# A change to a kernel

A Trainium2 kernel in raw Bass. Each change is traced through the code before it is run; then its result is given, and at the end why.

## The inputs

From the reference program:

~~~python
D_MODEL = 1024
BATCH = 1
SEQ = 1024
DEPTH = 1
HEAD_DIM = 64
SWA_HEADS = 8
SWA_KV_HEADS = 2
SWA_WINDOW = 128
DSA_HEADS = 8
DSA_KV_RANK = 128
IDX_HEADS = 8
IDX_DIM = 64
IDX_TOPK_MAX = 256
DSA_QBLOCK = 128
REL_BUCKETS = 32
REL_MAX_DIST = 128
N_SELF_HEADS = SWA_HEADS + DSA_HEADS
MEM_LEN = 256
MEM_HEADS = 4
MEM_HEAD_DIM = D_MODEL // MEM_HEADS
D_FF = 4 * D_MODEL
DN_ALPHA = (2.0 * DEPTH) ** 0.25
DN_BETA = (8.0 * DEPTH) ** -0.25
LN_EPS = 1e-5
NEG_INF = -1e30
IN_SPLITS = (SWA_HEADS * HEAD_DIM,
             SWA_KV_HEADS * HEAD_DIM,
             SWA_KV_HEADS * HEAD_DIM,
             DSA_HEADS * HEAD_DIM,
             DSA_KV_RANK,
             IDX_HEADS * IDX_DIM,
             IDX_DIM,
             IDX_HEADS)
D_IN = sum(IN_SPLITS)
MIX_WIDTH = (SWA_HEADS + DSA_HEADS) * HEAD_DIM
GRID_W = 64
CTX_LEN = 256
N_MIXERS = 2
M_HEADS = 4
M_DV = D_MODEL // M_HEADS
M_DK = M_DV // 2
M_CHUNK = 128
F_GROUPS = 8
F_GROUP_DIM = D_MODEL // F_GROUPS
def setup_inputs(seed=0):
    out = dict(first_inputs(seed))
    for name, value in second_inputs(seed + 1).items():
        if name != "x":
            out[name + "_2"] = value
    return out
def setup_inputs(seed=0):
    import zlib
    import numpy as np
    out = dict(_drawn_inputs(seed))
    spreads = {}
    factors = {'b_in': 4.199,
     'swa_sinks': 22.079,
     'dsa_kv_norm_g': 6.282,
     'idx_k_ln_g': 5.163,
     'idx_k_ln_b': 8.0,
     'b_o': 2.748,
     'xa_bq': 52.223,
     'xa_bkv': 4.273,
     'xa_bo': 2.711,
     'b_up': 3.939,
     'b_down': 2.961,
     'ffn_conv_b_2': 7.803}
    for name, (base, spread) in spreads.items():
        noise = np.random.default_rng([zlib.crc32(name.encode()), seed]).standard_normal(out[name].shape)
        drawn = base * np.exp(spread * noise) if base else spread * noise
        out[name] = __import__('jax').numpy.asarray(drawn.astype(out[name].dtype))
    for name, factor in factors.items():
        out[name] = (out[name] * factor).astype(out[name].dtype)
    return out
~~~

## The kernel

This version passes the check below. Parts that the changes do not touch are left out, as marked.

~~~python
from contextlib import ExitStack
import numpy as np
import concourse.bass as bass
from concourse import mybir
F32 = mybir.dt.float32
F32R = mybir.dt.float32r
BF16 = mybir.dt.bfloat16
I32 = mybir.dt.int32
ALU = mybir.AluOpType
ACT = mybir.ActivationFunctionType
AX = mybir.AxisListType
P = 128
D = 1024
T = 1024
NT = T // P
KC = D // P
MEM = 256
DH = 64
NH = 8
# ... lines 20 to 35 left out
ADA_N = 6 * D // NT
MISC = 2 * P + DH + NH
COLS = {}
_at = 0
for _name, _n in (("qa", 4), ("qb", 4), ("iq", 4), ("ka", 1), ("xq", 8), ("xk", 8), ("mq", 4),
                  ("pre_mix", 8), ("pre_ffn", 8), ("m_norm", 8), ("sh1", 8), ("sc1", 8), ("sh2", 8), ("sc2", 8),
                  ("c", 16)):
    COLS[_name] = (_at, _at + _n)
    _at += _n
N_COLS = _at
def bases(*stages):
    at, out = 0, {}
    for name, n in stages:
        out[name] = at
        at += n
# ... lines 51 to 57 stand in the diff
           ("mv", 8), ("mk", 4), ("mout", 8), ("down2", 96))
ORDER = (1, 0, 7, 6, 5, 4, 3, 2)
FIRST = 2
A_SLOTS = [(n, i) for n in range(-1, NT + 1) for i in range(NH) if NH * n + i <= NH * NT + 2]
BITS = 32
FIRST_ROUNDS = (1,) * 8 + (2,) * 9 + (1,) * 6
PLACES = ("first", "out", "query0", "banded", "ix0", "ix1", "turned", "ada", "query1")
def picking(n):
    return 0 <= n < NT and ORDER[n] >= 2
ADA_SLOTS = sorted([(n, i) for n in (-1, 1) for i in (1, 3, 5, 7)] + [(n, i) for n in (0, 6) for i in range(NH)])
def pick_rounds(n, i):
    g = NH * n + i + NH
    if g < len(FIRST_ROUNDS):
        a = sum(FIRST_ROUNDS[:g])
        return FIRST, a, a + (FIRST_ROUNDS[g] + 1) // 2, a + FIRST_ROUNDS[g]
    m, r = (n + 2, 0) if i == NH - 1 else (n + 1, 4 * i + 4)
    return (m, r, r + 2, r + 4) if picking(m) else None
def shared_jobs(n, i):
# ... lines 76 to 88 left out
    if k > FIRST and picking(k):
# ... lines 90 to 117 left out
def build_program(nc, I, out):
    with ExitStack() as ctx:
# ... lines 120 to 128 left out
        mods_d = nc.dram_tensor("mods_scratch", (2, 6 * D), F32, kind="Internal").ap()
        bias_d = nc.dram_tensor("bias_scratch", (2 * NH, P, N_BIAS), F32, kind="Internal").ap()
        x_d = nc.dram_tensor("x_scratch", (P, NT * D), F32, kind="Internal").ap()
        XR, XR_r = sb_twice("x_rows", [P, NT, D])
# ... lines 133 to 136 left out
        ROW = sb("rows", [P, 3, D])
        R, R_r = sb_twice("region", [P, 15936])
        ident = sb("ident", [P, P])
        ident_h = sb("ident_half", [P, P], BF16)
        EX, EX_r = sb_twice("extra", [P, 4096])
# ... lines 142 to 151 left out
        def view(base, at, shape):
            n = int(np.prod(shape))
            v = base[:, at:at + n]
            if len(shape) == 1:
                return v
            if len(shape) == 2:
                return v.rearrange("p (a b) -> p a b", a=shape[0])
            return v.rearrange("p (a b c) -> p a b c", a=shape[0], b=shape[1])
# ... lines 160 to 164 left out
        XRf = XR[:, :, :].rearrange("p a b -> p (a b)")
# ... lines 166 to 174 left out
        SB = view(EX, 0, (NH, 2 * P))
        LG = view(R, 11840, (2, T))
        PT = view(R, 13888, (16, P))
        RL = view(EX, 2048, (2, T))
# ... lines 179 to 199 left out
        far = view(ROWf, 2120, (NH,))
        sink = view(ROWf, 2128, (NH,))
        mx = view(ROWf, 2136, (NH,))
        nm = view(ROWf, 2144, (NH,))
        den = view(ROWf, 2152, (NH,))
        sd = view(ROWf, 2160, (NH,))
        es = view(ROWf, 2168, (NH,))
        nmd = view(ROWf, 2248, (NH,))
        dend = view(ROWf, 2256, (NH,))
        iwt = view(ROWf, 2184, (NT, NH))
        hot = view(R, 15024, (2, N_BIAS))
        cx = sb("cond", [P, KC, 2])
        relb = view(R, 11840, (2 * NH,))
# ... lines 213 to 220 stand in the diff
        XPT = view(R, 10240, (2, 8 * P))
        vrow = view(R, 13312, (D,))
        upb = view(R, 14336, (2, 2))
        WBr_f = [w[:, :, :].rearrange("p a b -> p (a b)") for w in WB_r]
        WRAW = [view(w, 0, (4 * BW,)) for w in (WB0f, WB1f)]
        WLO = [view(w, 0, (4 * BW,)) for w in WBr_f]
        WHI = [view(w, 4 * BW, (4 * BW,)) for w in WBr_f]
        X_HI = XT_r
        X_LO1 = Q_r
        X_LO2 = [view(v, 0, (KC, BW)) for v in (EX_r[:, :], XR_r[:, :, :].rearrange("p a b -> p (a b)"))]
        H_HI = view(R_r, 0, (4, T))
        H_LO = view(R_r, 4096, (4, T))
        X_LO3 = view(R_r, 0, (KC, T))
        X_LO0 = [view(R_r, at + k * T, (T,)) for at, ks in ((0, 4), (8192, 4)) for k in range(ks)]
        Q_HI, Q_LO = X_HI, X_LO1
# ... lines 236 to 243 left out
        ctxR = view(R, 11392, (2, D))
        hcT = view(R, 2048, (KC, MEM))
# ... lines 246 to 251 left out
        MMc = view(R, 7200, (MEM,))
# ... lines 253 to 281 left out
        o_slots = [view(EX, DV * i, (DV,)) for i in range(16)] + [view(WB0f, 1024 + DV * i, (DV,)) for i in range(4)]
# ... lines 283 to 296 left out
        UU = view(R, 8192, (2, T))
        GG = view(R, 10240, (2, T))
        TC = view(R, 12288, (2, T))
# ... lines 300 to 302 left out
        def s(name):
            if name not in S:
                S[name] = sem(name)
            return S[name]
        f_ready, f_free, t_ready, t_free = s("f_ready"), s("f_free"), s("t_ready"), s("t_free")
# ... lines 308 to 338 left out
        half_block("qb", 0, FT["qb0a"] + 2)
        half_block("qb", 1, FT["qb0b"] + 2)
# ... lines 341 to 352 left out
        def mi_tile(t):
            return FT["mif"] + t if t < 4 else TT["misc"] + t - 4
        WO0 = len(blocks)
        def fine_blocks(w, sem_, at, tiles):
            for j in range(4):
                fine.append(len(blocks))
                block_of([cols_of(w, 256 * j, 256 * j + 256)], sem_, at + tiles * (j + 1))
# ... lines 360 to 371 left out
        half_blocks(I["w_o"][0], "wo")
        for name, w, a0, n, ds_, tiles in (("xk", "xa_wkv", 0, 2, f_ready, 4), ("xv", "xa_wkv", D, 2, t_ready, 2)):
# ... lines 374 to 377 left out
        fine_blocks(I["xa_wq"][0], f_ready, FT["xq"], 4)
# ... lines 379 to 421 left out
        def xt2_n(i):
            return FT["xt2"] + i + (0 if i < KC else 2)
        def first_up_n(q):
            return FT["xt2"] + KC + q + (0 if q < 2 else KC)
# ... lines 426 to 430 left out
        def loaded(b):
            return 16 * sum(len(p) for i, (p, _, _) in enumerate(blocks[:b + 1]) if i % 2 == b % 2)
# ... lines 433 to 436 left out
        def _(sp):
            for t in range(NT):
                sp.dma_start(XR[:, t, :], I["x"][0, t * P:t * P + P, :]).then_inc(s(f"x_tile{t}"), 16)
                if t == 1:
                    for i, v in enumerate((I["ln_emb_g"], I["ln_emb_b"])):
                        sp.dma_start(ROW[:, i, :], v.partition_broadcast(P)).then_inc(rows_in, 16)
            def load(b):
                if b >= 2:
                    sp.wait_ge(blocks[b - 2][1], blocks[b - 2][2])
                if b in fine:
                    for piece in blocks[b][0]:
                        a, z, src = piece if b < WO0 else (0, cut(WRAW[b % 2], b).shape[2], piece)
# ... lines 449 to 457 left out
            for b in range(WO0):
# ... lines 459 to 465 left out
                                     ).then_inc(s("vb_out"), 16)
            def mods_out(n):
                job = ("ada", 3 * n + 2)
                sp.wait_ge(u_free[U_BANK[job]], U_AT[job] + 1)
                dst = mods_d[:, ADA_N * n:ADA_N * n + ADA_N].rearrange("r (a q c) -> r a q c", a=3, q=4)
                for q in range(4):
                    sp.dma_start(dst[:, :, q, :], modr[32 * q:32 * q + 2, n % 2, :, :]).then_inc(s(f"mods_out{n % 2}"), 16)
            sp.wait_ge(f_ready, FT["qb0b"] + 2)
            for n in range(NT):
                for j in range(ADA_N // ADA_W * n, ADA_N // ADA_W * (n + 1)):
                    if j >= 2:
                        sp.wait_ge(u_ready, UJ[("ada", j - 2)] + 1)
                    sp.dma_start(adaw[:, j % 2], cols_of(I["ada_w_2"][0], ADA_W * j, ADA_W * j + ADA_W)).then_inc(s(f"ada_in{j % 2}"), 16)
# ... lines 479 to 484 stand in the diff
            for i, (row, part) in enumerate(((0, 0), (0, 1), (0, 3), (0, 4), (1, 0), (1, 1))):
                sp.dma_start(modc[:, i, :], mods_d[row, D * part:D * part + D].rearrange("(k p) -> p k", p=P),
                             allow_slow_non_contiguous=True).then_inc(s("modc_in"), 16)
# ... lines 488 to 495 stand in the diff
            sp.dma_start(ctxR, I["ctx_2"][0].rearrange("(t p) d -> p t d", p=P)).then_inc(s("ctx_in"), 16)
            sp.wait_ge(s("gw_zero"), 2)
            for gi in range(2):
                for d in range(2):
                    a = 3072 + 8 * d + 4 * gi
                    sp.dma_start(GW[:, :, 64 * gi + 32 * d:64 * gi + 32 * d + 4], cols_of(m_w, a, a + 4)).then_inc(s("gw_in"), 16)
                    sp.dma_start(gb[32 * d:32 * d + 4, gi:gi + 1], I["m_in_b_2"][0, a:a + 4].rearrange("(p c) -> p c", c=1)).then_inc(s("gw_in"), 16)
            load(XO0 + 2)
            load(XO0 + 3)
            sp.wait_ge(s("k_half"), HALVES[XO0 + 2])
            with sp.Fori(0, N_UP) as g:
                for j in range(2):
                    sp.wait_ge(t_ready, g * 16 + (TT["down"] - 8 + 8 * j))
# ... lines 509 to 517 left out
            for t in range(NT):
                sp.wait_ge(s("ln_done"), 3 * NT + t + 1)
                sp.dma_start(x_d[:, D * t:D * t + D], XR[:, t, :]).then_inc(s(f"x_tile{t}"), 16)
# ... lines 521 to 523 left out
            for j in range(4):
# ... lines 525 to 527 left out
                sp.dma_start(OB[j % 2], I["m_in_b_2"][0, 2048 + DV * j:2304 + DV * j].partition_broadcast(P)).then_inc(s(f"wo_in{j % 2}"), 16)
# ... lines 529 to 534 left out
            for h in range(2):
                sp.dma_start(XRf[:, 4 * D * h:4 * D * h + 4 * D], x_d[:, 4 * D * h:4 * D * h + 4 * D]).then_inc(s("x_back"), 16)
# ... lines 537 to 539 left out
            for t in range(NT // 2):
                sp.wait_ge(s("x_new"), t + 1)
                sp.dma_start(x_d[:, D * t:D * t + D], XR[:, t, :]).then_inc(s("x_out2"), 16)
# ... lines 543 to 577 left out
            sp.dma_start(XRf[:, 0:4 * D], x_d[:, 0:4 * D]).then_inc(s("x_back2"), 16)
            for t in range(NT):
                sp.wait_ge(s("x_new"), NT + t + 1)
                sp.dma_start(out[0, t * P:t * P + P, :], XR[:, t, :]).then_inc(s("out_done"), 16)
            sp.wait_ge(s("out_done"), 16 * NT)
        @block.tensor
        def _(pe):
# ... lines 585 to 592 left out
            def transposes(name, src, ready, ready_at, halves=range(2)):
                for h in halves:
                    pe.wait_ge(ready, ready_at(h))
                    for k in range(KC):
                        n = FT[name] + 8 * h + k
                        o = bank(n)
                        for j in range(4):
                            m = pe.transpose(o[:, j * P:j * P + P], src[:, 4 * h + j, k * P:k * P + P], ident[:, :])
                        m.then_inc(f_ready, 1)
            def gemm_f(name, n0, w, chunks, x=XT, halves=2, width=BW):
                n = n0
                for f in chunks:
                    for h in range(halves):
# ... lines 606 to 632 left out
            def product_t(name, b0, x_hi, x_lo, ready=None):
                for j in range(2):
                    for q in range(2):
                        b = b0 + 2 * j + q
                        pe.wait_ge(s("w_lo"), split_count(b))
                        w = W_DOWN[b % 2]
                        for t in range(NT):
                            n = out_tile(name, j, t)
                            if q == 0:
                                o = bank(n) if t < 4 else bank_t(n)
                                if j == 0 and ready:
                                    ready(t)
                            else:
                                o = PS[:, n % 4 if t < 4 else 4 + n % 4, :]
                            m = product(o, [(pair(x_hi, x_lo, every, 4 * q + k, slice(t * P, t * P + P)), pair(*w, every, k, every))
                                            for k in range(4)], first=(q == 0), last=(q == 1))
                            if q == 1:
                                m.then_inc(f_ready if t < 4 else t_ready, 1)
                        if q == 0:
                            m.then_inc(s("k_half"), 1)
# ... lines 653 to 662 left out
            def turn_x0(h):
                pe.wait_ge(s("ln_done"), 4 * h + 4)
                for k in range(KC):
                    o = bank(x0_tile(KC * h + k))
                    for j in range(4):
                        m = pe.transpose(o[:, j * P:j * P + P], XR[:, 4 * h + j, k * P:k * P + P], ident[:, :])
# ... lines 669 to 710 left out
                if q < 2:
                    m.then_inc(s("mi_half"), 1)
            for f in range(4):
                split_weights(QB0 + f // 2)
                column_tile(FT["qb1"] + f, QB0 + f // 2, f % 2, 1)
            for f in range(2):
                column_tile(FT["qb0a"] + f, QB0, f, 0)
            pe.wait_ge(s("ck_ready"), 2)
            for i, src in ((0, cR), (2, ikn)):
                for h in range(2):
                    o = bank(FT["ckT"] + i + h)
                    for j in range(4):
                        m = pe.transpose(o[:, j * P:j * P + P], src[:, 4 * h + j, :], ident[:, :])
# ... lines 724 to 730 stand in the diff
                if h >= 2:
                    pe.wait_ge(s("ix0_e"), h - 1)
                for c in range(2):
                    m = pe.matmul(PS[:, 2 * (h % 2) + c, 0:(b + 1) * P - BW * c if c else BW], lhsT=iqT[hp, h // 2, b * P:b * P + P],
                                  rhs=ikT[hp, BW * c:min(BW * c + BW, (b + 1) * P)], start=True, stop=True)
                m.then_inc(s("ix0_l"), 1)
            pe.wait_ge(t_free, TT["wo"])
            pe.wait_ge(s("attn_in"), 16 * 7)
            pe.wait_ge(s("cx_ready"), 1)
            def shared(job):
                b, at = U_BANK[job], U_AT[job]
                if at > 0:
                    pe.wait_ge(u_free[b], at)
                if b == 3 and at == 0:
                    pe.wait_ge(s("ix0_e"), NH)
                if b == 3 and at == U_EARLY[3]:
                    pe.wait_ge(s("d_e"), LATE_AT - 1)
# ... lines 748 to 795 left out
            def sparse_logits(g):
# ... lines 797 to 801 left out
                if g >= 2:
                    pe.wait_ge(s("d_e"), g - 1)
# ... lines 804 to 806 left out
                if picking(n):
                    pe.wait_ge(s("picked"), n - FIRST + 1)
                for a in range(0, L, BW):
                    z = min(L, a + BW)
                    o = PS[:, 2 * (g % 2) + a // BW, 0:z - a]
                    ins = pe.matmul(o, lhsT=QL[:, g % NH, :], rhs=cT[:, a:z], start=True, stop=not picking(n))
                    if picking(n):
# ... lines 814 to 842 left out
            for n, i in A_SLOTS:
                g, jobs = NH * n + i, shared_jobs(n, i)
                def job(place):
                    if place in jobs:
                        kinds[jobs[place][0]](*jobs[place][1:])
                if 0 <= g + 1 < NH * NT:
                    sparse_logits(g + 1)
                for place in ("first", "out", "query0", "banded"):
                    job(place)
                if 0 <= g - 1 < NH * NT:
                    sparse_transposes(g - 1)
                job("ix0")
                if 0 <= g - 2 < NH * NT:
                    sparse_values(g - 2)
                for place in ("ix1", "turned", "ada", "query1"):
# ... lines 858 to 877 stand in the diff
                    w = split_weights(XQ0 + j2)
                    for f in range(2):
                        for h in range(2):
                            o = bank(FT["xq"] + 4 * j2 + 2 * f + h)
                            product(o, [(pair(*w, every, k, slice(f * P, f * P + P)),
                                         (X_HI[:, k, h * BW:h * BW + BW], X_LO0[k][:, h * BW:h * BW + BW])) for k in range(KC)]
                                    ).then_inc(f_ready, 1)
            pe.wait_ge(f_free, FT["xq"] + 16)
            pe.wait_ge(t_free, TT["xo"])
            def memory_logits(i, heads):
                for h in heads:
                    for kk in range(2):
                        m = pe.matmul(PS[:, 2 * (i % 2) + h // 2, (h % 2) * MEM:(h % 2) * MEM + MEM],
# ... lines 891 to 920 left out
            product_t("xo", XO0, Q_HI, Q_LO)
# ... lines 922 to 942 left out
            def turn_half(h):
                pe.wait_ge(s("ln_done"), 2 * NT + 4 * h + 4)
                for k in range(KC):
                    o = bank(xt2_n(KC * h + k))
                    for j in range(4):
                        m = pe.transpose(o[:, j * P:j * P + P], XR[:, 4 * h + j, k * P:k * P + P], ident[:, :])
# ... lines 949 to 986 left out
            def gates(name, x, halves, width):
                for h in range(halves):
# ... lines 989 to 1071 left out
            gates("cg", hcT, 1, MEM)
            gemm_t(TT["ck"], weights(M0), x=hcT, tiles=2)
            transposes("xtm", XR, s("xr_norm"), lambda h: 4 * h + 4)
# ... lines 1075 to 1132 left out
            product_t("mout", MO0, X_HI, X_LO3)
# ... lines 1134 to 1204 left out
        def _(act):
# ... lines 1206 to 1211 left out
            def load_rows(*rows):
                for i, v in rows:
                    act.dma_start(ROW[:, i, :], v.partition_broadcast(P)).then_inc(rows_in, 16)
# ... lines 1215 to 1223 left out
            def empty_high(name, sem_, scale=lambda k: 1.0):
                for i in range(16):
                    n = FT[name] + i
                    act.wait_ge(f_ready, n + 1)
                    act.activation(X_HI[:, i % KC, BW * (i // KC):BW * (i // KC) + BW], PS[:, n % 4, :], ACT.Copy, scale=scale(i % KC)).then_inc(s(sem_), 1)
# ... lines 1229 to 1231 left out
            def layer_norm(i, beside=None):
                for t in range(NT + 1):
                    if t < NT:
                        tile_root(i, t)
                    if t >= 1:
                        act.wait_ge(s("ln_half"), NT * i + t)
                        act.activation(XR[:, t - 1, :], XR[:, t - 1, :], ACT.Copy, scale=rs[:, t - 1:t]).then_inc(s("ln_scaled"), 1)
                    if beside:
                        beside(t)
# ... lines 1241 to 1243 left out
            def empty(n, out_ap, bias=0.0, scale=1.0, width=BW, rows=P, func=ACT.Identity):
                act.wait_ge(f_ready, n + 1)
                act.activation(out_ap, PS[0:rows, n % 4, 0:width], func, bias=bias, scale=scale).then_inc(f_free, 1)
            def empty_xt(name, scale=None, bias=None):
                for h in range(2):
                    for k in range(KC):
                        o = XT[:, k, BW * h:BW * h + BW]
                        if scale is None:
                            empty(FT[name] + 8 * h + k, o)
                        else:
                            empty(FT[name] + 8 * h + k, o, bias=bias(k), scale=scale(k))
            for g in range(2):
                empty(FT["vb"] + g, vb[0:NH, g, :], width=N_BIAS, rows=NH)
# ... lines 1257 to 1265 left out
            layer_norm(0, first_columns)
            act.wait_ge(cols_in, 16)
            def column_out(n, name, dst, f, h):
                empty(n, dst[:, f, BW * h:BW * h + BW], bias=cols[:, COLS[name][0] + f:COLS[name][0] + f + 1])
# ... lines 1270 to 1275 left out
            act.wait_ge(s("ln_done"), NT)
            attn_in = s("attn_in")
            act.dma_start(mrow[:, 0:P], I["b_in"][0, 640:768].partition_broadcast(P)).then_inc(s("misc_in"), 16)
            act.dma_start(mrow[:, P:2 * P], I["b_in"][0, 1280:1408].partition_broadcast(P)).then_inc(s("misc_in"), 16)
            act.dma_start(mrow[:, 2 * P:MISC], I["b_in"][0, 1920:1992].partition_broadcast(P)).then_inc(s("misc_in"), 16)
            act.dma_start(kvg, I["dsa_kv_norm_g"][0].partition_broadcast(P)).then_inc(s("misc_in"), 16)
            act.dma_start(ikg[:, 0, :], I["idx_k_ln_g"][0].partition_broadcast(P)).then_inc(s("misc_in"), 16)
            act.dma_start(ikg[:, 1, :], I["idx_k_ln_b"][0].partition_broadcast(P)).then_inc(s("misc_in"), 16)
            act.dma_start(wuk, I["dsa_w_uk"][0].rearrange("h c d -> c h d")).then_inc(s("wuk_in"), 16)
            act.dma_start(wuv, I["dsa_w_uv"][0].rearrange("h c d -> c h d")).then_inc(attn_in, 16)
            act.dma_start(sink, I["swa_sinks"][0].partition_broadcast(P)).then_inc(attn_in, 16)
# ... lines 1287 to 1295 left out
            for h in range(2):
                a, z = BW * h, BW * h + BW
                empty(FT["ka"] + h, kaS[:, h, :], bias=cols[:, COLS["ka"][0]:COLS["ka"][1]])
# ... lines 1299 to 1304 left out
            empty(FT["ukT"], wukT.rearrange("p a b -> p (a b)"))
# ... lines 1306 to 1312 left out
            act.wait_ge(f_ready, FT["qb1"] + 4)
            for f in range(4):
                column_out(FT["qb1"] + f, "qb", Q[:, 4:8, :], f, 1)
# ... lines 1316 to 1323 left out
            for f in range(2):
                column_out(FT["qb0a"] + f, "qb", Q[:, 4:8, :], f, 0)
            for i, dst in ((0, cT), (2, ikT)):
                for h in range(2):
                    empty(FT["ckT"] + i + h, dst[:, BW * h:BW * h + BW])
            for f in range(2):
                column_out(FT["qb0b"] + f, "qb", Q[:, 4:8, :], 2 + f, 0)
# ... lines 1331 to 1337 left out
            def empty_shared(job):
# ... lines 1339 to 1350 left out
                elif kind == "query":
                    n, r = job[1:]
                    ins = act.activation(QL[:, r:NH:2, :], o.rearrange("p (a b) -> p a b", a=4), ACT.Copy, scale=-(DH ** -0.5))
# ... lines 1354 to 1356 left out
                elif kind == "ix":
# ... lines 1358 to 1360 left out
                    if i >= 2:
                        act.wait_ge(s("ix_s"), i - 1)
                    ins = act.activation(RL[:, h % 2, a:z], o[:, 0:z - a], ACT.Relu, scale=DH ** -0.5)
# ... lines 1364 to 1370 left out
            for h in range(NH):
                act.wait_ge(s("ix0_l"), h + 1)
                if h >= 2:
                    act.wait_ge(s("ix_s"), h - 1)
                act.activation(RL[:, h % 2, 0:L], PSf[:, 1024 * (h % 2):1024 * (h % 2) + L], ACT.Relu,
                               scale=DH ** -0.5).then_inc(s("ix0_e"), 1)
            for n, i in A_SLOTS:
# ... lines 1378 to 1381 left out
                if 0 <= g - 1 < NH * NT:
                    h, L = (g - 1) % NH, (ORDER[(g - 1) // NH] + 1) * P
                    act.wait_ge(s("d_r"), g)
                    act.activation(LG[:, h % 2, 0:L], LG[:, h % 2, 0:L], ACT.Copy, scale=dend[:, h:h + 1]).then_inc(s("d_n"), 1)
                for place in ("first", "out", "query0"):
                    job(place)
                if 0 <= g < NH * NT:
# ... lines 1389 to 1392 left out
                    act.activation(LG[:, g % 2, 0:L], PSf[:, 1024 * (g % 2):1024 * (g % 2) + L], ACT.Exp, bias=nmd[:, i:i + 1], scale=-1.0,
                                   accum_out=dend[:, i:i + 1]).then_inc(s("d_e"), 1)
# ... lines 1395 to 1406 left out
                        act.wait_ge(u_ready, UJ[("d_out", n2 - 1)] + 1)
                    act.activation(OL[:, h, :], PS[:, 6, 0:P], ACT.Copy).then_inc(s("d_oe"), 1)
                for place in ("ix1", "turned", "ada", "query1"):
                    job(place)
                if i == 4 and 0 <= n + 1 < NT:
                    window_exp(n + 1)
                if (n, i) == (NT - 2, NH - 1):
                    act.wait_ge(s("picked"), sum(map(picking, range(NT))))
                    act.dma_start(out_row, I["b_o"][0].partition_broadcast(P)).then_inc(rows_in, 16)
                if (n, i) == (NT - 1, 4):
                    split_block(WO0)
            for b in U_COUNT:
                act.wait_ge(u_free[b], U_COUNT[b])
# ... lines 1420 to 1440 stand in the diff
                for h in range(2):
                    empty(FT["xq"] + 2 * f + h, Q[:, f, BW * h:BW * h + BW], bias=cols[:, COLS["xq"][0] + f:COLS["xq"][0] + f + 1])
                    if 2 * f + h in (5, 9, 13):
                        split_block(XQ0 + 2 + (2 * f + h - 5) // 4)
            for i in range(NT + 1):
                if i >= 1:
                    t = i - 1
                    act.wait_ge(s("x_t"), t + 1)
                    act.activation(XPT[:, t % 2, :], PSf[:, 2048 + 1024 * (t % 2):3072 + 1024 * (t % 2)], ACT.Copy).then_inc(s("x_te"), 1)
                if i < NT:
                    act.wait_ge(s("x_m"), i + 1)
                    for h in range(XH):
                        ins = act.activation(XP[:, i % 2, h * MEM:h * MEM + MEM],
                                             PSf[:, 1024 * (i % 2) + h * MEM:1024 * (i % 2) + h * MEM + MEM], ACT.Exp,
                                             bias=xn[:, i % 2, h:h + 1], scale=XD ** -0.5, accum_out=xd[:, i % 2, h:h + 1])
# ... lines 1456 to 1469 left out
            layer_norm(2, third_columns)
# ... lines 1471 to 1505 left out
            def context_columns(t):
                if t == 5:
                    act.wait_ge(s("mod_ready"), 1)
                    for k in range(KC):
                        n = FT["ctxT"] + k // 2
                        act.wait_ge(f_ready, n + 1)
                        ins = act.activation(hcT[:, k, :], PS[:, n % 4, MEM * (k % 2):MEM * (k % 2) + MEM], ACT.Identity,
                                             bias=modc[:, 4, k:k + 1], scale=modc[:, 5, k:k + 1])
                        if k % 2 == 1:
                            ins.then_inc(f_free, 1)
            layer_norm(3, context_columns)
            rows2_in = s("rows2_in")
            def load_rows2(*rows):
                for dst, v in rows:
                    act.dma_start(dst, v.partition_broadcast(P)).then_inc(rows2_in, 16)
            mb = I["m_in_b_2"][0]
            act.wait_ge(s("ln_done"), 4 * NT)
            load_rows2((krow, mb[512:1024]), (ROW[:, 2, :], mb[1024:2048]))
            def gate_inputs(name, halves, width):
                act.wait_ge(s("gw_in"), 128)
                for h in range(halves):
# ... lines 1527 to 1529 left out
                    empty(n, li[0:GR, at], bias=gb[0:GR, 0:1], width=width, rows=GR)
# ... lines 1531 to 1537 left out
            def gates_exp(i, w):
                act.wait_ge(s("g_b"), i + 1)
                mark(act.activation(enm[0:GR, 0:w], tmp[0:GR, 0:w], ACT.Exp, scale=-1.0))
                act.activation(wsr[0:GR, 0:w], lf[0:GR, 0:w], ACT.Exp).then_inc(s("g_e"), 1)
            def weights_ctx(i):
# ... lines 1543 to 1546 left out
                for h in range(MH):
                    ins = act.activation(WIc[:, i % 2, h * P:h * P + P], PS[:, 4, h * P:h * P + P], ACT.Exp,
                                         bias=MPB[:, d * MH + h, c:c + 1], scale=-1.0)
                ins.then_inc(s("m_w"), 1)
            def scan():
                for j, (c, d) in enumerate(X_STEPS):
# ... lines 1553 to 1557 left out
                    for h in range(MH):
                        ins = act.activation(WI[:, i % 2, h * P:h * P + P], PS[:, 0, h * P:h * P + P], ACT.Exp,
                                             bias=MPB[:, d * MH + h, c:c + 1], scale=-1.0)
# ... lines 1561 to 1582 left out
            gate_inputs("cg", 1, MEM)
            root(3)
            empty_xt("xtm", scale=lambda k: modc[:, 1, k:k + 1], bias=lambda k: modc[:, 0, k:k + 1])
            gates(0, MEM)
            gates_exp(0, MEM)
# ... lines 1588 to 1597 left out
            for n in range(8):
                if n % 2 == 0:
                    weights_ctx(n // 2)
                empty(FT["mq"] + n, qT[:, n // 2, BW * (n % 2):BW * (n % 2) + BW],
# ... lines 1602 to 1608 left out
            for h in range(MH):
                for half in range(2):
                    empty(FT["kT"] + 2 * h + half, kT[:, h, BW * half:BW * half + BW])
# ... lines 1612 to 1618 left out
            load_rows2((ROW[:, 0, :], mods_d[0, 2 * D:3 * D]), (ROW[:, 1, :], I["ada_b_2"][0, 2 * D:3 * D]),
                       (ROW[:, 2, :], I["post_mix_g_2"][0]))
            split_block(MO0)
            empty_high("yT", "y_hi", scale=lambda k: cols[:, COLS["m_norm"][0] + k:COLS["m_norm"][0] + k + 1])
            for b in range(MO0 + 1, MO0 + 4):
                split_block(b)
            def new_rows(t):
                u = NT + t
                act.wait_ge(s("x_new"), t + 1)
                mark(act.activation(XN[:, t, :], XR[:, t, :], ACT.Square, accum_out=ve[:, u:u + 1]))
                settled()
                act.activation(sdv[:, u:u + 1], ve[:, u:u + 1], ACT.Sqrt, bias=eps_col, scale=1.0 / D).then_inc(s("x_sd"), 1)
            def scale_rows(t):
                act.wait_ge(s("x_rs"), t + 1)
                act.activation(XN[:, t, :], XR[:, t, :], ACT.Copy, scale=rs[:, NT + t:NT + t + 1]).then_inc(s("xn_act"), 1)
            def modulated(i):
# ... lines 1635 to 1638 left out
                act.activation(XS[:, i % 4, :], PS[:, n % 4, :], ACT.Identity, bias=modc[:, 2, k:k + 1],
                               scale=modc[:, 3, k:k + 1]).then_inc(f_free, 1)
# ... lines 1641 to 1663 left out
            def first_chunk2(n, dst, h):
                act.wait_ge(f_ready, n + 1)
                act.activation(dst[:, 0, BW * h:BW * h + BW], PS[:, n % 4, :], ACT.Copy).then_inc(f_free, 1)
# ... lines 1667 to 1670 left out
            for n, dst, h in ((1, GG, 0), (2, UU, 1), (3, GG, 1)):
                first_chunk2(FT["up2"] + n, dst, h)
# ... lines 1673 to 1675 left out
            load_rows2((ROW[:, 0, :], mods_d[0, 5 * D:6 * D]), (ROW[:, 1, :], I["ada_b_2"][0, 5 * D:6 * D]),
                       (ROW[:, 2, :], I["post_ffn_g_2"][0]))
            def chunk2(g, c, split_next):
                act.wait_ge(s("hidden"), g * 4 + (c + 1))
                for m in range(4):
                    n = FT["up2"] + 4 * c + m
                    dst = (UU, GG)[m // 2]
                    act.wait_ge(f_ready, g * 16 + (n + 1))
                    act.activation(dst[:, c % 2, BW * (m % 2):BW * (m % 2) + BW], PS[:, n % 4, :], ACT.Copy).then_inc(f_free, 1)
# ... lines 1685 to 1703 left out
        def _(dve):
# ... lines 1705 to 1723 left out
            def tile_stats(t, rows, eps, rms, c=0, halves=range(2)):
                u = NT * c + t
                for j in halves:
# ... lines 1727 to 1741 left out
            def layer_norm(i, finish, beside=None, half_known=False):
                for t in range(NT + 1):
                    if t < NT:
                        finish(t)
                        tile_stats(t, XR[:, t, :], LN_EPS, False, halves=(1,) if half_known else range(2))
                    if t >= 1:
                        tile_rstd(i, t - 1)
                        dve.scalar_tensor_tensor(XR[:, t - 1, :], XR[:, t - 1, :], mv[:, t - 1, 0:1], ROW[:, 0, :],
                                                 ALU.subtract, ALU.mult).then_inc(s("ln_half"), 1)
                    if beside:
                        beside(t)
# ... lines 1753 to 1764 left out
            layer_norm(0, first_tile, first_columns)
# ... lines 1766 to 1868 left out
            def index_sum(k, h):
# ... lines 1870 to 1877 left out
                if h == 0:
                    dve.tensor_scalar(score[:, k % 2, 0:L], RL[:, 0, 0:L], iwt[:, b, 0:1], None, ALU.mult).then_inc(s("ix_s"), 1)
                else:
                    dve.wait_ge(s("ix_s"), i)
                    dve.scalar_tensor_tensor(score[:, k % 2, 0:L], RL[:, h % 2, 0:L], iwt[:, b, h:h + 1], score[:, k % 2, 0:L],
                                             ALU.mult, ALU.add).then_inc(s("ix_s"), 1)
# ... lines 1884 to 1888 left out
            for n, i in A_SLOTS:
# ... lines 1890 to 1903 left out
                if n + 2 > FIRST and picking(n + 2):
# ... lines 1905 to 1912 left out
                if 0 <= g < NH * NT:
                    dve.wait_ge(s("d_e"), g + 1)
                    dve.reciprocal(dend[:, i:i + 1], dend[:, i:i + 1]).then_inc(s("d_r"), 1)
                if rounds:
                    pick(rounds[0], rounds[2], rounds[3])
                if i == 5 and 0 <= m < NT:
                    window_sum(m)
                t = g - NH * (NT - 1) - 2
                if 0 <= t < NT:
                    if t == 0:
                        dve.wait_ge(rows_in, 32 + 16)
                    dve.scalar_tensor_tensor(XR[:, t, :], XR[:, t, :], ALPHA, out_row, ALU.mult, ALU.add).then_inc(s("resid"), 1)
            for t in range(NT):
# ... lines 1926 to 1933 stand in the diff
                        dve.wait_ge(s(sem_), KC * h + k + 1)
                        if scale is None:
                            dve.tensor_tensor(dst[k][:, v], PS[:, n % 4, :], X_HI[:, k, v], ALU.subtract).then_inc(f_free, 1)
                        else:
                            dve.scalar_tensor_tensor(dst[k][:, v], PS[:, n % 4, :], scale(k), X_HI[:, k, v], ALU.mult,
                                                     ALU.subtract).then_inc(f_free, 1)
            def residual(i, name=None):
                dve.wait_ge(rows_in, 32 + 48 * (i + 1))
                for t in range(NT):
                    if name and t % 4 == 0:
                        dve.wait_ge(f_ready, FT[name] + 2 * t + 8)
                    dve.scalar_tensor_tensor(XR[:, t, :], XR[:, t, :], ALPHA, ROW[:, 2, :], ALU.mult,
                                             ALU.add).then_inc(s("resid"), 1)
            def add_tile(name, i, j, t, known=False):
                n = out_tile(name, j, t)
                ready, free = (f_ready, f_free) if t < 4 else (t_ready, t_free)
                dve.wait_ge(s("resid"), NT * i + t + 1)
                dve.wait_ge(ready, n + 1)
                v = XR[:, t, BW * j:BW * j + BW]
                dve.tensor_tensor(v, v, PS[:, n % 4 if t < 4 else 4 + n % 4, :], ALU.add).then_inc(free, 1)
                if j == 1 or known:
                    dve.wait_ge(free, n + 1)
                if known:
                    mark(dve.bn_stats(st[:, 2 * t, :], v))
            dve.wait_ge(rows_in, 32 + 48)
# ... lines 1959 to 1972 stand in the diff
                    dve.wait_ge(s("x_s"), i + 1)
                    mark(dve.tensor_reduce(xm[:, i % 2, :], PSf[:, 1024 * (i % 2):1024 * (i % 2) + 1024]
                                           .rearrange("p (a b) -> p a b", a=XH), AX.X, ALU.max))
                    settled()
                    dve.tensor_scalar(xn[:, i % 2, :], xm[:, i % 2, :], -XD ** -0.5, None, ALU.mult).then_inc(s("x_m"), 1)
                if i >= 2:
                    t = i - 2
                    dve.wait_ge(s("x_o"), t + 1)
                    v = PSf[:, 2048 + 1024 * (t % 2):3072 + 1024 * (t % 2)].rearrange("p (a b) -> p a b", a=8)
                    q = (slice(None), slice(None), slice(t * P, t * P + P))
                    mark(dve.tensor_copy(Q_HI[q], v))
                    settled()
                    dve.tensor_tensor(Q_LO[q], v, Q_HI[q], ALU.subtract).then_inc(s("x_oe"), 1)
                if i < NT:
# ... lines 1987 to 1990 left out
                    dve.tensor_tensor(v, v, over_last(xd[:, i % 2, :], MEM), ALU.mult).then_inc(s("x_n"), 1)
# ... lines 1992 to 2029 left out
            layer_norm(2, lambda t: add_tile("xo", 1, 1, t), third_columns, True)
# ... lines 2031 to 2041 left out
            def add_down(g, m):
                dve.wait_ge(t_ready, g * 16 + (TT["down"] + m + 1))
                v = XR[:, m % 8, BW * (m // 8):BW * (m // 8) + BW]
# ... lines 2045 to 2054 left out
            def finish_down(t):
                at = TT["down"] + 16 * G
                for i, (t2, j) in enumerate(LAST_TILES):
# ... lines 2058 to 2060 left out
                    v = XR[:, t2, BW * j:BW * j + BW]
                    dve.tensor_tensor(v, v, PS[:, 4 + (at + i) % 4, :], ALU.add).then_inc(t_free, 1)
                dve.wait_ge(t_free, at + LAST_ADDS[t][-1] + 1)
            layer_norm(3, finish_down)
# ... lines 2065 to 2070 left out
            for t in range(NT):
                dve.wait_ge(s("ln_done"), 3 * NT + t + 1)
                stats(t, XR[:, t, :], 2)
            mean_square(NT, RMS_EPS)
            rstd(NT, 3)
            for t in range(NT):
                dve.wait_ge(s(f"x_tile{t}"), 32)
                dve.tensor_scalar(XR[:, t, :], XR[:, t, :], rs[:, t:t + 1], None, ALU.mult).then_inc(s("xr_norm"), 1)
# ... lines 2079 to 2236 left out
            gates_abs(0, MEM)
# ... lines 2238 to 2240 left out
            def keys(name, dst, tiles):
                for t in range(tiles):
                    n = TT[name] + t
                    dve.wait_ge(t_ready, n + 1)
                    dve.scalar_tensor_tensor(dst[:, t, :], PS[:, 4 + n % 4, :], DK ** -0.5, krow, ALU.mult, ALU.add).then_inc(t_free, 1)
            def values(name, dst, tiles):
                for j in range(2):
                    for t in range(tiles):
                        n = TT[name] + tiles * j + t
                        dve.wait_ge(t_ready, n + 1)
                        dve.tensor_tensor(dst[:, t, 2 * j:2 * j + 2, 0:DV], PS[:, 4 + n % 4, :].rearrange("p (a b) -> p a b", a=2),
                                          ROW[:, 2, BW * j:BW * j + BW].rearrange("p (a b) -> p a b", a=2), ALU.add).then_inc(t_free, 1)
            keys("ck", KX, 2)
            gates_sum(0, MEM, CTX_STEPS)
            gates_max(CTX_STEPS, MMc, 0, 4)
            gates_end(MEM, MMc)
# ... lines 2257 to 2308 left out
            def add_gated(t):
                tile_rstd(4, t)
                dve.wait_ge(f_free if t < 4 else t_free, out_tile("mout", 1, t) + 1)
                dve.scalar_tensor_tensor(XR[:, t, :], Q[:, t, :], rs[:, t:t + 1], XR[:, t, :], ALU.mult, ALU.add).then_inc(s("x_new"), 1)
# ... lines 2313 to 2315 left out
            def scale_rows(t):
                dve.wait_ge(s("x_rs"), t + 1)
                dve.tensor_scalar(XN[:, t, :], XR[:, t, :], rs[:, NT + t:NT + t + 1], None, ALU.mult).then_inc(s("xn_dve"), 1)
# ... lines 2319 to 2328 left out
            x_low("yT", "y_hi", [X_LO3[:, k, :] for k in range(KC)], scale=lambda k: cols[:, COLS["m_norm"][0] + k:COLS["m_norm"][0] + k + 1])
# ... lines 2330 to 2361 left out
            def convolve2(g, c):
                dve.wait_ge(f_free, g * 16 + (FT["up2"] + 4 * c + 4))
                k = cw[:, c % 4, :]
                src, dst = rows_of(GG[:, c % 2, :]), rows_of(TC[:, c % 2, :])
                dve.tensor_scalar(dst, src, k[:, 1:2], k[:, 3:4], ALU.mult, ALU.add).then_inc(s("taps"), 1)
                dve.wait_ge(s("taps"), g * 8 + (2 * c + 1))
                dve.scalar_tensor_tensor(dst[:, :, 1:], src[:, :, :-1], k[:, 0:1], dst[:, :, 1:], ALU.mult, ALU.add).then_inc(s("taps"), 1)
                dve.wait_ge(s("taps"), g * 8 + (2 * c + 2))
                dve.scalar_tensor_tensor(dst[:, :, :-1], src[:, :, 1:], k[:, 2:3], dst[:, :, :-1], ALU.mult, ALU.add).then_inc(s("conv"), 1)
# ... lines 2371 to 2408 left out
        def _(pool):
# ... lines 2410 to 2419 left out
            def offset(i, beside=None):
                pool.wait_ge(rows_in, 32 + 48 * i)
                for t in range(NT):
# ... lines 2423 to 2425 left out
                    pool.tensor_tensor(XR[:, t, :], XR[:, t, :], ROW[:, 1, :], ALU.add).then_inc(s("ln_done"), 1)
# ... lines 2427 to 2440 left out
            def causal(m):
                pool.wait_ge(s("ix_s"), NH * (m - FIRST + 1))
# ... lines 2443 to 2446 left out
            for m in range(NT):
                if m > FIRST and picking(m):
# ... lines 2449 to 2453 left out
            low_block(WO0)
            low_block(WO0 + 1)
            low_block(WO0 + 2)
            low_block(WO0 + 3)
# ... lines 2458 to 2497 left out
            pool.wait_ge(s("ln_done"), 4 * NT)
# ... lines 2499 to 2548 left out
            def add_branch():
                for t in range(NT):
                    pool.wait_ge(s("b_norm"), t + 1)
                    pool.tensor_tensor(XR[:, t, :], XR[:, t, :], Q[:, t, :], ALU.add).then_inc(s("x_new"), 1)
# ... lines 2553 to 2586 left out
def host_layout(inputs):
# ... lines 2588 to 2591 left out
    parts = {"qa": col(b_in[0:512]), "qb": col(b_in[768:1280]), "iq": col(b_in[1408:1920]), "ka": col(b_in[512:640]),
             "xq": col(a["xa_bq"][0]), "xk": col(a["xa_bkv"][0, :D]), "mq": col(a["m_in_b_2"][0, :512]),
             "pre_mix": col(a["pre_mix_g_2"][0]), "pre_ffn": col(a["pre_ffn_g_2"][0]), "m_norm": col(a["m_norm_g_2"][0]),
             "sh1": col(ada_b[0:D]), "sc1": col(ada_b[D:2 * D]), "sh2": col(ada_b[3 * D:4 * D]), "sc2": col(ada_b[4 * D:5 * D]),
# ... lines 2596 to 2611 left out
def kernel(**inputs):
# ... lines 2613 to 2618 left out
    out = nc.dram_tensor("out_dram", (1, T, D), F32, kind="ExternalOutput").ap()
# ... lines 2620 to 2622 left out
~~~

## The check

Each version is built for the chip and then run in the instruction-level simulator with its race detector on. The run must end, and the outputs must be finite and agree with the reference within bounds. A version can fail by a data race, a semaphore race, a deadlock, NaN or inf, wrong values, a read of memory that it has not written, or a refusal by the build. The simulator fills memory that was never written with NaN and refuses most reads of bytes that still belong to an earlier tile.

## Change 1, to the kernel above

~~~diff
--- before.py
+++ after.py
@@ -51,7 +51,7 @@
     out["end"] = at
     return out
 FT = bases(("vb", 2), ("xt0a", 8), ("qa1", 3), ("xt0b", 8), ("qa2", 5), ("iq", 8), ("ka", 2), ("ukT", 1),
-           ("mif", 4), ("qb1", 4), ("qb0a", 2), ("ckT", 4), ("qb0b", 2), ("wof", 8), ("memT", 4), ("xk", 8), ("xt1", 16), ("xq", 16), ("xof", 8), ("xt2", 16),
+           ("mif", 4), ("qb1", 4), ("qb0a", 2), ("ckT", 4), ("qb0b", 2), ("memT", 4), ("wof", 8), ("xk", 8), ("xt1", 16), ("xq", 16), ("xof", 8), ("xt2", 16),
            ("up", 64), ("ctxT", 4), ("cg", 1), ("xtm", 16), ("mg", 2), ("mq", 8), ("mvf", 8), ("mkf", 4), ("kT", 8),
            ("yT", 16), ("moutf", 8), ("xtf", 16), ("up2", 88))
 TT = bases(("misc", 4), ("wo", 8), ("xv", 4), ("xo", 8), ("down", 128), ("ck", 2), ("cv", 4),
@@ -213,8 +213,8 @@
         vb = view(R, 11904, (2, N_BIAS))
         ikn = view(R, 12700, (NT, 2 * DH))
         kaS = view(R, 14000, (2, BW))
-        memR = view(R, 0, (2, D))
-        memT = view(R, 2048, (KC, MEM))
+        memR = view(EX, 2048, (2, D))
+        memT = view(EX, 0, (KC, MEM))
         xkT = view(R, 4096, (KC, MEM))
         xv = view(R, 6144, (2, D))
         XP = view(R, 8192, (2, XH * MEM))
@@ -479,6 +479,8 @@
                 if n > 0:
                     mods_out(n - 1)
             mods_out(NT - 1)
+            sp.wait_ge(s("ix_s"), NH * sum(map(picking, range(NT))))
+            sp.dma_start(memR, I["mem"][0].rearrange("(t p) d -> p t d", p=P)).then_inc(s("mem_in"), 16)
             load(WO0)
             for j in range(2):
                 sp.wait_ge(s(f"mods_out{j}"), 64 * 4)
@@ -488,8 +490,7 @@
             for b in U_COUNT:
                 sp.wait_ge(u_free[b], U_COUNT[b])
             load(WO0 + 1)
-            sp.dma_start(memR, I["mem"][0].rearrange("(t p) d -> p t d", p=P)).then_inc(s("mem_in"), 16)
-            sp.dma_start(vrow, I["xa_bkv"][0, D:2 * D].partition_broadcast(P)).then_inc(s("mem_in"), 16)
+            sp.dma_start(vrow, I["xa_bkv"][0, D:2 * D].partition_broadcast(P)).then_inc(s("vrow_in"), 16)
             for b in range(WO0 + 2, XO0 + 2):
                 load(b)
             sp.wait_ge(s("x_oe"), NT)
@@ -724,7 +725,7 @@
                     m.then_inc(f_ready, 1)
             for f in range(2):
                 column_tile(FT["qb0b"] + f, QB0 + 1, f, 0)
-            pe.wait_ge(f_free, FT["wof"])
+            pe.wait_ge(f_free, FT["memT"])
             b = ORDER[FIRST]
             for h in range(NH):
                 hp = slice(DH * (h % 2), DH * (h % 2) + DH)
@@ -858,20 +859,21 @@
                     job(place)
             for b in U_COUNT:
                 pe.wait_ge(u_free[b], U_COUNT[b])
-            product_t("wo", WO0, Q_HI, Q_LO, lambda t: pe.wait_ge(s("q_lo"), t + 1))
-            pe.wait_ge(s("mem_in"), 32)
+            pe.wait_ge(s("d_e"), NH * NT)
+            pe.wait_ge(s("mem_in"), 16)
             for k in range(0, KC, 2):
                 o = bank(FT["memT"] + k // 2)
                 for i in range(2):
                     for t in range(2):
                         m = pe.transpose(o[:, (2 * i + t) * P:(2 * i + t) * P + P], memR[:, t, (k + i) * P:(k + i) * P + P], ident[:, :])
                 m.then_inc(f_ready, 1)
+            product_t("wo", WO0, Q_HI, Q_LO, lambda t: pe.wait_ge(s("q_lo"), t + 1))
             pe.wait_ge(f_free, FT["xk"])
             for j in range(2):
                 gemm_f("xk", FT["xk"] + 4 * j, weights(WO0 + 4 + j), range(4), x=memT, halves=1, width=MEM)
             for j in range(2):
+                transposes("xt1", XR, s("ln_done"), lambda h: NT + 4 * h + 4, (j,))
                 gemm_t(TT["xv"] + 2 * j, weights(WO0 + 6 + j), x=memT, tiles=2)
-            transposes("xt1", XR, s("ln_done"), lambda h: NT + 4 * h + 4)
             pe.wait_ge(f_free, FT["xq"])
             for j in range(2):
                 for j2 in (2 * j, 2 * j + 1):
@@ -1420,21 +1422,20 @@
             act.wait_ge(s("resid"), NT)
             for t in range(NT):
                 act.activation(Q_HI[:, :, t * P:t * P + P], Q[:, :, t * P:t * P + P], ACT.Copy).then_inc(s("q_hi"), 1)
+                if t == 0:
+                    for k in range(0, KC, 2):
+                        empty(FT["memT"] + k // 2, memT[:, k:k + 2, :].rearrange("p a b -> p (a b)"))
             split_block(WO0 + 1)
             for j in range(2):
                 act.wait_ge(s(f"mods_out{j}"), 64 * 4)
             load_rows((0, I["ln1_g"][0]), (1, I["ln1_b"][0]))
             split_block(WO0 + 2)
             split_block(WO0 + 3)
-            def memory_columns(t):
-                if t == 5:
-                    for k in range(0, KC, 2):
-                        empty(FT["memT"] + k // 2, memT[:, k:k + 2, :].rearrange("p a b -> p (a b)"))
-            layer_norm(1, memory_columns)
+            layer_norm(1)
             for f in range(KC):
                 empty(FT["xk"] + f, xkT[:, f, :], bias=cols[:, COLS["xk"][0] + f:COLS["xk"][0] + f + 1], width=MEM)
+            empty_high("xt1", "x1_hi")
             split_block(XQ0)
-            empty_high("xt1", "x1_hi")
             split_block(XQ0 + 1)
             load_rows((0, I["ln2_g"][0]), (1, I["ln2_b"][0]), (2, I["xa_bo"][0]))
             for f in range(KC):
@@ -1926,8 +1927,8 @@
                 v = (slice(None), slice(None), slice(t * P, t * P + P))
                 dve.wait_ge(s("q_hi"), t + 1)
                 dve.tensor_tensor(Q_LO[v], Q[v], Q_HI[v], ALU.subtract).then_inc(s("q_lo"), 1)
-            def x_low(name, sem_, dst, scale=None):
-                for h in range(2):
+            def x_low(name, sem_, dst, scale=None, halves=range(2)):
+                for h in halves:
                     v = slice(BW * h, BW * h + BW)
                     for k in range(KC):
                         n = FT[name] + KC * h + k
@@ -1959,14 +1960,14 @@
             for t in range(NT):
                 add_tile("wo", 0, 0, t, True)
             layer_norm(1, lambda t: add_tile("wo", 0, 1, t), half_known=True)
-            dve.wait_ge(s("mem_in"), 32)
+            dve.wait_ge(s("vrow_in"), 16)
             for j in range(2):
+                x_low("xt1", "x1_hi", X_LO0, halves=(j,))
                 for t in range(2):
                     n = TT["xv"] + 2 * j + t
                     dve.wait_ge(t_ready, n + 1)
                     dve.tensor_tensor(xv[:, t, BW * j:BW * j + BW], PS[:, 4 + n % 4, :], vrow[:, BW * j:BW * j + BW],
                                       ALU.add).then_inc(t_free, 1)
-            x_low("xt1", "x1_hi", X_LO0)
             residual(1, "xt1")
             for i in range(NT + 2):
                 if i < NT:
~~~

### Trace

1. Hunks in order.
 - FT: `memT` (4) moves ahead of `wof` (8), which affects f_ready/f_free numbers and PSUM banks n % 4.
 - `memR` goes from R 0..2048 to EX 2048..4096, and `memT` from R 2048..4096 to EX 0..2048.
 - SP: the memR DMA moves before `load(WO0)` behind a wait on `ix_s`; vrow gets its own semaphore `vrow_in`.
 - PE: an early wait is renamed to `FT["memT"]`. The memory transposes precede `product_t("wo")` behind `d_e` and `mem_in` 16. `xt1` halves alternate with the `xv` pairs.
 - ACT: the memT emptying moves into the q_hi loop at t == 0, and `empty_high("xt1")` precedes `split_block(XQ0)`.
 - DVE: `x_low` takes `halves` and alternates with the xv adds; the wait becomes `vrow_in`.

2. FT numbers. Let E be the end of `qb0b`. Before, wof = E..E+7 and memT = E+8..E+11. Now memT = E..E+3 and wof = E+4..E+11. `xk` starts at E+12 either way, so every later base keeps its value. The early wait was f_free >= E and is still E. Using `FT["wof"]` there would have asked for E+4 before memT existed; the rename avoids that. The banks also agree: memT takes 0..3, wof starts at bank (E+4) % 4, the same residue as E. Left-out lines that name `FT["wof"]` cannot be examined.

3. Does the DMA overwrite live RL? RL is EX 2048..4096 (2 x 1024), exactly memR. ACT writes `RL[:, h % 2, ...]`, and DVE `index_sum` reads it and increments `ix_s` once per head. With `ORDER = (1, 0, 7, 6, 5, 4, 3, 2)`, picking holds for n = 2..7, six blocks, so the wait is for 48. The first block increments it too (ACT waits `s("ix_s"), h - 1` there), and `causal(m)` uses NH * (m - FIRST + 1), which for m = 7 is 48. So 48 is the last read of RL, and ACT's writes precede those reads. The DMA is ordered behind both.

4. Can SP hang there? `mods_out(NT - 1)` before it needs ada job 23, in the last of 24 ADA slots, (6, 7). The index sums are all needed by `causal(7)`, ahead of block 7's logits. Neither needs WO0. `load(WO0)` follows, and its first use shown is `split_block(WO0)` at slot (7, 4). No cycle follows from the new wait.

5. Does memT collide with SB? SB is EX 0..2048. ACT writes memT after `act.wait_ge(u_free[b], U_COUNT[b])` and `act.wait_ge(s("resid"), NT)`. The resid increments on DVE start at g = 58, with the eighth at g = 65, after `window_sum` in DVE's order: at i == 5, with its last block no later than n = 7 (g = 61). The eighth increment is therefore behind it. PE's shared reads are covered through u_free, and PE's transposes themselves come after its own u_free waits. The other EX names printed are `X_LO2` and `o_slots`; their uses stand in left-out lines, and o_slots belong to the second mixer.

6. PSUM banks 0..3 under the early memT transposes. Sparse logits write `PS[:, 2 * (g % 2) + a // BW]`, banks 0..3, and ACT's Exp reads them before incrementing `d_e`. 64 heads give 64 increments; PE waits `NH * NT` = 64, so all reads are over. Shared jobs also use bank 3 (`if b == 3`), whose reads are behind `pe.wait_ge(u_free[b], U_COUNT[b])`. The logits of g and g+1 can fill four banks at L = 1024, leaving no room there for transposes, and values sit in bank 6. This early start was formerly protected by q_lo; the d_e wait takes its place.

7. First trips around memT. PE waits mem_in 16, one DMA's full count, then writes tiles E..E+3 and raises f_ready to E+4. ACT copies q_hi t = 0, then empties four tiles: f_ready E+1..E+4, f_free to E+4. PE next runs wo tile E+4, needing q_lo 1 (DVE after q_hi 1) and, if `bank(n)` waits on the tile four earlier, f_free E+1. ACT then goes on with t = 1..7. PE's memory part needs nothing from q_lo, so no circle forms.

8. Could f_free be met by mixed increments? ACT adds E+1..E+4, DVE adds the next eight in `add_tile`. DVE's first add waits f_ready >= E+5, which PE raises in the q == 1 pass, after q == 0 took the banks of tiles E+4..E+7. The body of `bank` is left out; reuse of those four banks requires memT's four emptyings. The increments are therefore ordered. ACT's xk increments come after PE's `pe.wait_ge(f_free, FT["xk"])`, which also shows memT fully written before `gemm_f("xk")`.

9. The interleaved tail. PE: xk 8 tiles, xt1 half 0, xv 0..1, xt1 half 1, xv 2..3. ACT: xk, then all 16 `empty_high`, then `split_block(XQ0)`. DVE: x_low half 0, two xv adds, x_low half 1, two adds. Half 0 needs ln_done NT + 4; each tile passes PE, ACT (`x1_hi`), DVE (f_free). The xv adds wait t_ready TT["xv"] + 1, 2, which PE issues right after half 0. Half 1, the same. Had ACT kept `split_block(XQ0)` first, it would wait for a load behind xv 0, which stands after half 0: a circle. The moved line breaks it. Pool's `low_block(XQ0)` is in left-out lines.

10. f_free at xk to xt1: DVE's first xt1 increment needs x1_hi 1, issued by ACT after its eight xk empties on a strict FIFO engine. The Trainium skill's PSUM page gives that FIFO. Order holds.

11. Overwrites from earlier x_low. X_LO0 covers R 0..4096 and 8192..12288. xkT is 4096..6144, xv 6144..8192, vrow 13312..14336; all disjoint. Old memT at R 2048..4096 would have been destroyed before xv, but it now lies in EX. X_HI is also Q_HI, yet PE finished wo before xk and xt1. `x1_hi` counts 8 * h + k + 1, right for `halves=(j,)`.

12. vrow: its DMA still follows the u_free waits, and DVE waits `vrow_in` 16, one increment of 16. LG (11840..13888) and PT (13888..15936) overlap it as before; this position does not move. `residual(1, "xt1")` still follows both x_low halves and waits f_ready xt1 + 8 and + 16 before XR changes. The ROW reload stays after all 16 `empty_high`, so f_ready xt1 + 16 implies ln_done 2 * NT first.

13. Operands: PE transposes fp32 EX as it did fp32 R, ACT writes SBUF from PSUM, and no space is added. One semaphore is added; the Trainium skill gives 256, and the total here cannot be formed.

14. Weighing: no printed fault remains. The riskiest access is the memR DMA over RL, closed by `sp.wait_ge(s("ix_s"), NH * sum(map(picking, range(NT))))`; next come the bank writes, closed by `pe.wait_ge(s("d_e"), NH * NT)`. What is left is an unseen EX tenant or an unseen Pool order. The forecast is a pass.

Verdict before the run: it passes the check (chance of passing: 84 in 100).

### Result

The version passed the check. It also gave the right result on a Trainium2 chip.

## Why change 1 passed

A near version deadlocked:

~~~text
DeadlockException: Deadlock detected!
simulate(): machine quiescent with 73 timeline(s) still parked — deadlock:
  core 0 I-13147: parked on SemWait { wait: SyncWait { sync_type: semaphore, id: 104, ant_name: Some("w_in0"), wait_mode: sem_ge_imm, wait_value: Some(176), wait_reg: None }, receive_overhead_ns: 8 }
  core 0 I-16681: parked on SemWait { wait: SyncWait { sync_type: semaphore, id: 217, ant_name: Some("x1_hi"), wait_mode: sem_ge_imm, wait_value: Some(1), wait_reg: None }, receive_overhead_ns: 7 }
[cut]
~~~

From that version to this one:

~~~diff
--- before.py
+++ after.py
@@ -1435,6 +1435,6 @@
             for f in range(KC):
                 empty(FT["xk"] + f, xkT[:, f, :], bias=cols[:, COLS["xk"][0] + f:COLS["xk"][0] + f + 1], width=MEM)
+            empty_high("xt1", "x1_hi")
             split_block(XQ0)
-            empty_high("xt1", "x1_hi")
             split_block(XQ0 + 1)
             load_rows((0, I["ln2_g"][0]), (1, I["ln2_b"][0]), (2, I["xa_bo"][0]))
~~~

The easiest place to break was ACT's order after the `xk` empties. The change makes PE run `transposes("xt1", ..., (j,))` before the `gemm_t` for `xv` pair j. It also makes DVE run `x_low(..., halves=(j,))` before that pair's adds. `empty_high("xt1", "x1_hi")` therefore has to come before `split_block(XQ0)`.

In the near version ACT stood at `split_block(XQ0)`. That is likely I-13147, parked on `w_in0` at 176. The load it needs waits in `load(b)` on `blocks[b - 2]`, which is the first `xv` block if `XQ0` is WO0 + 8; that definition is left out. Its `t_ready` comes from the `gemm_t` after half 0 of `xt1`. Half 0 has eight tiles on four banks. Reuse needs DVE's `f_free`, and DVE, likely I-16681, was parked on `x1_hi` at 1, which ACT gives only after the split.

In the kernel before the change both `xv` products came ahead of all `xt1` transposes, so the split could come first.

The deciding rule comes from the code: a wait must not stand ahead of the increment that its own producer needs. The message names no engine, but its two printed waits, on `w_in0` and on `x1_hi`, fit the two ends of this circle. The new place of `memR` over `RL` is kept safe by the `ix_s` wait for 48, six picked blocks times eight heads. The result was also right on the chip.

The trace in hindsight. Step 9 decided it: it named the circle that "Had ACT kept `split_block(XQ0)` first" would make, and the near version's run shows that deadlock. Recounted: 48 `ix_s` increments, 64 `d_e`, ada job 23 in the last of 24 slots, `X_LO0` in R 0..4096 and 8192..12288.

Steps 5, 8 and 9 rested partly on left-out lines: `window_sum` and other users of EX, the body of `bank`, and Pool's part for `XQ0`. The pass settles for these runs the doubts about another tenant of EX, Pool's order and unseen uses of `FT["wof"]`.

To carry over. When PE's products are interleaved with transposes whose banks another engine must empty, check that the emptying engine does not first wait for a weight load that one of the delayed products releases.
